# A change to a kernel

A Trainium2 kernel in Tile for eight cores. Each change is traced through the code before it is run; then its result is given, and at the end why.

## The inputs

From the reference program:

~~~python
D_MODEL = 1024
BATCH = 1
SEQ = 2048
DEPTH = 1
PLE_DIM = 256
RWKV_HEADS = 8
RWKV_HEAD_DIM = 64
RWKV_WIDTH = RWKV_HEADS * RWKV_HEAD_DIM
DECAY_LORA = 64
AAA_LORA = 64
MV_LORA = 32
GATE_LORA = 128
LNX_EPS = 64e-5
SWA_Q_HEADS = 8
SWA_KV_HEADS = 2
SWA_HEAD_DIM = 64
SWA_GROUP = SWA_Q_HEADS // SWA_KV_HEADS
SWA_WIDTH = SWA_Q_HEADS * SWA_HEAD_DIM
SWA_KV_WIDTH = SWA_KV_HEADS * SWA_HEAD_DIM
WINDOW = 128
BLOCK = 128
ATTN_SCALE = 1.0 / math.sqrt(SWA_HEAD_DIM)
REL_BUCKETS = 32
REL_MAX_DIST = 128
MIX_WIDTH = RWKV_WIDTH + SWA_WIDTH
D_FF = 4 * D_MODEL
NORM_EPS = 1e-6
RWKV_COLS = 3 * RWKV_WIDTH + DECAY_LORA + AAA_LORA + GATE_LORA
SWA_COLS = SWA_WIDTH + 2 * SWA_KV_WIDTH
IN_COLS = RWKV_COLS + SWA_COLS
kernel_name = "hymba_rwkv7_swa_sink_hybrid"
_drawn_inputs = setup_float32
def setup_float32(seed: int = 0) -> dict:
    key = jax.random.key(0)
    ks = iter(jax.random.split(key, 40))
    f32 = jnp.float32
    def nrm(shape, scale):
        return jax.random.normal(next(ks), shape, f32) * scale
    def gain(shape):
        return 1.0 + nrm(shape, 0.05)
    L, Lm1 = DEPTH, DEPTH - 1
    return {
        "x": nrm((BATCH, SEQ, D_MODEL), 1.0),
        "p": nrm((DEPTH, BATCH, SEQ, PLE_DIM), 1.0),
        "norm_mix_g": gain((L, D_MODEL)),
        "w_in": nrm((L, D_MODEL, IN_COLS), D_MODEL ** -0.5),
        "mu_shift": jax.random.uniform(next(ks), (L, RWKV_COLS), f32),
        "w0": jax.random.uniform(next(ks), (L, RWKV_WIDTH), f32, -5.0, 0.0),
        "w_up": nrm((L, DECAY_LORA, RWKV_WIDTH), 0.1),
        "a0": nrm((L, RWKV_WIDTH), 0.1),
        "a_up": nrm((L, AAA_LORA, RWKV_WIDTH), 0.5 * AAA_LORA ** -0.5),
        "g_up": nrm((L, GATE_LORA, RWKV_WIDTH), GATE_LORA ** -0.5),
        "vres_down": nrm((Lm1, D_MODEL, MV_LORA), D_MODEL ** -0.5),
        "mu_vres": jax.random.uniform(next(ks), (Lm1, MV_LORA), f32),
        "v0": 1.0 + nrm((Lm1, RWKV_WIDTH), 0.1),
        "vres_up": nrm((Lm1, MV_LORA, RWKV_WIDTH), 0.5 * MV_LORA ** -0.5),
        "k_k": 0.85 + nrm((L, RWKV_WIDTH), 0.05),
        "k_a": 1.0 + nrm((L, RWKV_WIDTH), 0.05),
        "r_k": nrm((L, RWKV_HEADS, RWKV_HEAD_DIM), 0.1),
        "lnx_g": gain((L, RWKV_WIDTH)),
        "lnx_b": nrm((L, RWKV_WIDTH), 0.01),
        "sinks": nrm((L, SWA_Q_HEADS), 1.0),
        "rel_bias": nrm((REL_BUCKETS, SWA_Q_HEADS), 0.5),
        "w_out": nrm((L, MIX_WIDTH, D_MODEL), MIX_WIDTH ** -0.5),
        "norm_mlp_g": gain((L, D_MODEL)),
        "w_ff_up": nrm((L, D_MODEL, D_FF), D_MODEL ** -0.5),
        "w_ff_down": nrm((L, D_FF, D_MODEL), D_FF ** -0.5),
        "ple_proj": nrm((L, PLE_DIM, D_MODEL), PLE_DIM ** -0.5),
        "ple_norm_g": gain((L, D_MODEL)),
        "ple_gate": nrm((L, D_MODEL, D_MODEL), D_MODEL ** -0.5),
        "final_norm_g": gain((D_MODEL,)),
    }
def setup_float32(seed=0):
    import zlib
    import numpy as np
    out = dict(_drawn_inputs(seed))
    spreads = {}
    factors = {'w_up': 3.183,
     'a0': 3.799,
     'k_k': 14.715,
     'k_a': 2.73,
     'lnx_g': 3.455,
     'lnx_b': 30.276,
     'sinks': 8.0,
     'ple_norm_g': 3.36,
     'rel_bias': 3.228}
    for name, (base, spread) in spreads.items():
        noise = np.random.default_rng([zlib.crc32(name.encode()), seed]).standard_normal(out[name].shape)
        drawn = base * np.exp(spread * noise) if base else spread * noise
        out[name] = __import__('jax').numpy.asarray(drawn.astype(out[name].dtype))
    for name, factor in factors.items():
        out[name] = (out[name] * factor).astype(out[name].dtype)
    return out
def setup_inputs():
    return {k: jnp.asarray(v).astype(jnp.bfloat16) for k, v in setup_float32(0).items()}
~~~

## The kernel

This version passes the check below. Parts that the changes do not touch are left out, as marked.

~~~python
import math
from contextlib import ExitStack
import ml_dtypes
import numpy as np
import concourse.bass as bass
from concourse import mybir
from concourse.libnrt import PhysicalAddress, get_dma_mask_from_physical, logical_to_physical_core_id
F32 = mybir.dt.float32
BF = mybir.dt.bfloat16
ACT = mybir.ActivationFunctionType
OP = mybir.AluOpType
AX = mybir.AxisListType
GROUPS = [list(range(8))]
NEG = -1.0e30
def input_shard_spec():
    return {}
def _constants():
    i = np.arange(128)
    same64 = (i[:, None] // 64) == (i[None, :] // 64)
    same16 = (i[:, None] // 16) == (i[None, :] // 16)
    ident = np.eye(128)
    center = ident - same64 / 64.0
# ... lines 23 to 28 left out
    scan = np.tile((np.arange(256) % 64 != 0) * 1.0, (128, 1))
# ... lines 30 to 44 left out
def _route(arm):
    node = arm.node_id_4 & 1
    first = arm.logical - arm.logical % 8
    phys = [logical_to_physical_core_id(first + r, node, trn_type="TRN2") for r in range(8)]
    masks = [get_dma_mask_from_physical(p, phys[0]) for p in phys]
    me = arm.logical % 8
    assert phys[me] == arm.pa.phys
    return me, phys[0], masks[me], sum(bin(m).count("1") for m in masks[1:])
def kernel(tc, ins, outs):
# ... lines 54 to 58 left out
    wd = nc.dram_tensor("relvec", [8, 384], BF, kind="Internal")
    pid = nc.sync.partition_id()
    V, S, G, PE = nc.vector, nc.scalar, nc.gpsimd, nc.tensor
# ... lines 62 to 66 left out
    ):
        pools = {}
        def bank(name="b", dt=F32, tag=None):
            tag, bufs = pools[tag or pools["tag"]]
            return pools["pool"].tile([128, 512] if dt == F32 else [128, 1024], dt, name=name, tag=tag, bufs=bufs)
        def behind(*issued):
            stack = ExitStack()
            for i in issued:
                stack.enter_context(tc.issue_after(i.ins))
            return stack
        def use(tag):
            pools["tag"] = tag
# ... lines 79 to 85 left out
        xin = kp.tile([128, 2, 1024], BF, name="xin")
        W = rp.tile([128, 2, 4, 4, 128], BF, name="W")
        BK = rp.tile([128, 4, 4, 2, 64], BF, name="BK")
        AR = rp.tile([128, 4, 4, 2, 64], BF, name="AR")
        xh = W[:, 0, 0:2].rearrange("p a c t -> p (a c t)")
        xd = ins["x"][0]
        cb = kp.tile([128, 1280], BF, name="cb")
        ident, center, ones = cb[:, 0:128], cb[:, 128:256], cb[:, 256:384]
        mmk, ndk, adk, aok, scanm, flip = cb[:, 384:512], cb[:, 512:640], cb[:, 640:768], cb[:, 768:896], cb[:, 896:1152], cb[:, 1152:1280]
        flag = kp.tile([128, 10], F32, name="flag")
        pr = kp.tile([42, 128], BF, name="pr")
        pr2 = kp.tile([16, 128], BF, name="pr2")
# ... lines 98 to 103 left out
        def row(eng, nm):
            src = ins[nm][0]
            if nm == "r_k":
                src = src.rearrange("h d -> (h d)")
            n = dict(rows)[nm]
            dst, o = (pr, off[nm]) if off[nm] < 42 else (pr2, off[nm] - 42)
            eng.dma_start(out=dst[o : o + n, :], in_=src.rearrange("(b p) -> b p", p=128))
        wtiles = [wp.tile([128, 8, 512], BF, name=f"win{i}", tag="w8k") for i in range(5)]
# ... lines 112 to 114 left out
        def load_win(gi):
            c = order[gi]
            t = wtiles[gi // 2][:, :, (gi % 2) * 256 : (gi % 2) * 256 + 256]
            nc.sync.dma_start(out=t, in_=win_d[:, :, c : c + 256])
            for half in range(2):
                wcol[c + 128 * half] = t[:, :, half * 128 : half * 128 + 128]
        lw = rp.tile([128, 2, 512], BF, name="lw")
        V.memset(lw[:], 0.0)
        gup = rp.tile([128, 512], BF, name="gup")
        hot = rp.tile([33, 384], BF, name="hot")
        rb = rp.tile([33, 8], BF, name="rb")
        snk = rp.tile([128, 8], BF, name="snk")
        pin = rp.tile([128, 2, 256], BF, name="pin")
        gple = kp.tile([128, 1024], BF, name="gple")
        gfin = kp.tile([128, 1024], BF, name="gfin")
        wple = kp.tile([128, 2, 1024], BF, name="wple")
# ... lines 131 to 164 left out
        def stream(pool, tag, src, rows_, i, bufs):
            t = pool.tile([128, 8, 512] if not rows_ else [128, 4, 1024], BF, name="wst", tag=tag, bufs=bufs)
            nc.sync.dma_start(out=t[:], in_=src[:, i * 4 : i * 4 + 4, :] if rows_ else src[:, :, i * 512 : i * 512 + 512])
            return t[:]
# ... lines 169 to 172 left out
        prm = kp.tile([128, 58], F32, name="prm")
        pb = bank("prb", BF, tag="sol")
        PE.transpose(pb[:, 0:42], pr[:], ident[0:42, 0:42])
        V.tensor_copy(out=prm[:, 0:42], in_=pb[:, 0:42])
        nhalf = kp.tile([128, 8], F32, name="nhalf")
        V.memset(nhalf[:], -0.5)
        epsc = kp.tile([128, 2], F32, name="epsc")
        V.memset(epsc[:, 0:1], 64e-5)
        V.memset(epsc[:, 1:2], 1e-6)
        def rstda(out, in_, bias):
            S.activation(out=out, in_=in_, func=ACT.Ln, bias=bias)
            return S.activation(out=out, in_=out, func=ACT.Exp, scale=-0.5)
        def rstdp(out, in_, eps):
            G.tensor_scalar(out=out, in0=in_, scalar1=eps, scalar2=None, op0=OP.add)
            G.tensor_tensor(out=out, in0=out, in1=nhalf[:, 0 : out.shape[1]], op=OP.pow)
        def par(nm, i):
            return prm[:, off[nm] + i : off[nm] + i + 1]
        if True:
            ss = kp.tile([128, 3], F32, name="ss")
            rs = kp.tile([128, 3], F32, name="rs")
            junk = BK[:, 0:2].rearrange("p a c b t -> p (a c b t)")
            dg = sp.tile([128, 3, 128], BF, name="dg")
            xs = [xh, xin[:, 0], xin[:, 1]]
            for t in (1, 2, 0):
                if t == 2:
                    jv = AR[:, 0:2].rearrange("p a c b t -> p (a c b t)")
                    V.scalar_tensor_tensor(out=jv, in0=xs[t], scalar=1.0 / 1024.0, in1=xs[t], op0=OP.mult, op1=OP.mult, accum_out=ss[:, t : t + 1])
                else:
                    S.activation(out=junk, in_=xs[t], func=ACT.Square, scale=1.0 / 32.0, accum_out=ss[:, t : t + 1])
# ... lines 202 to 205 left out
            for t in (1, 2, 0):
                V.tensor_scalar(out=dg[:, t], in0=ident, scalar1=rs[:, t : t + 1], scalar2=None, op0=OP.mult)
            hT = rp.tile([128, 8, 384], BF, name="hT")
            for k in range(8):
# ... lines 210 to 214 left out
                else:
                    V.tensor_scalar(out=hT[:, k], in0=b[:, 0:384], scalar1=par("norm_mix_g", k), scalar2=None, op0=OP.mult)
            prx = kp.tile([128, 40], F32, name="prx")
            o1 = off["mu_shift"]
            V.tensor_scalar(out=prx[:, 0:14], in0=prm[:, o1 : o1 + 14], scalar1=-1.0, scalar2=1.0, op0=OP.mult, op1=OP.add)
            o1 = off["w0"]
            V.tensor_scalar(out=prx[:, 14:22], in0=prm[:, o1 : o1 + 8], scalar1=0.5, scalar2=None, op0=OP.mult)
            o1 = off["k_a"]
            V.tensor_scalar(out=prx[:, 22:26], in0=prm[:, o1 : o1 + 4], scalar1=0.5, scalar2=None, op0=OP.mult)
            V.tensor_scalar(out=prx[:, 26:30], in0=prm[:, o1 : o1 + 4], scalar1=-0.5, scalar2=1.0, op0=OP.mult, op1=OP.add)
            rkm = rp.tile([128, 4, 128], BF, name="rkm")
            for j in range(4):
                V.tensor_scalar(out=rkm[:, j], in0=ones, scalar1=par("r_k", j), scalar2=None, op0=OP.mult)
            def proj(blk, out, tag="prep"):
                b = bank("zb", tag=tag)
                w = wcol[blk * 128]
                for k in range(8):
                    PE.matmul(b[:, 0:257], lhsT=w[:, k], rhs=hT[:, k, 127:384], start=(k == 0), stop=(k == 7))
                m = sp.tile([128, 256], BF, name="zm", bufs=2)
                S.mul(out=m[:], in_=b[:, 0:256], mul=par("mu_shift", blk))
                return V.scalar_tensor_tensor(out=out, in0=b[:, 1:257], scalar=prx[:, blk : blk + 1], in1=m[:], op0=OP.mult, op1=OP.add)
            xwa = rp.tile([128, 256], BF, name="xwa")
            xg = rp.tile([128, 256], BF, name="xg")
# ... lines 238 to 240 left out
            S.activation(out=xg[:], in_=xg[:], func=ACT.Tanh, scale=0.5)
            V.tensor_scalar(out=xg[:], in0=xg[:], scalar1=0.5, scalar2=0.5, op0=OP.mult, op1=OP.add)
            wv8 = rp.tile([8, 384], BF, name="wv8")
            b = bank("rel_b", tag="sol")
# ... lines 245 to 247 left out
            biasN = rp.tile([128, 8, 256], BF, name="biasN")
# ... lines 249 to 254 left out
            vT = rp.tile([128, 4, 256], BF, name="vT")
            Pend = rp.tile([128, 4, 4], F32, name="Pend")
            E = rp.tile([128, 4, 256], BF, name="E")
            Fb = rp.tile([128, 4, 256], BF, name="Fb")
            GR = rp.tile([128, 4, 4, 2, 64], BF, name="GR")
            GT, Rf = GR[:, :, :, 0, :], GR[:, :, :, 1, :]
            BKT = rp.tile([128, 4, 4, 128], BF, name="BKT")
            UV = rp.tile([128, 2, 4, 4, 64], BF, name="UV")
            idp = rp.tile([128, 4, 4, 64], BF, name="idp")
            Rg = rp.tile([128, 4, 256], BF, name="Rg")
            Z = rp.tile([128, 5, 4, 128], BF, name="Z")
            XK = rp.tile([128, 4, 4, 128], BF, name="XK")
            zero = rp.tile([128, 512], BF, name="zero")
# ... lines 268 to 271 left out
            idr = rp.tile([128, 4, 64], BF, name="idr")
# ... lines 273 to 276 left out
            NDt = [sp.tile([128, 4, 128], BF, name=f"ND{c}") for c in range(4)]
            ABt = [sp.tile([128, 4, 128], BF, name=f"AB{c}") for c in range(4)]
            PPt = [sp.tile([128, 256], BF, name=f"PP{c}") for c in range(2)]
# ... lines 280 to 284 left out
            def ch(ap):
                return ap.rearrange("p (c t) -> p c t", c=4)
            def m4(out, lhsT, rhs, start=True, stop=True):
                for c in range(4):
                    PE.matmul(out[:, c * 128 : c * 128 + 128], lhsT=lhsT[:, c], rhs=rhs[:, c], start=start, stop=stop, skip_group_check=True)
            def v4(b):
                return b[:].rearrange("p (j t) -> p j t", j=4)
            cnt = [0]
            def evict(out, in_):
                cnt[0] += 1
                if cnt[0] % 2:
                    V.tensor_copy(out=out, in_=in_)
                else:
                    S.copy(out=out, in_=in_)
# ... lines 299 to 301 left out
            D4t = [sp.tile([128, 4, 128], BF, name=f"D4{c}") for c in range(4)]
            for c in range(4):
                G.memset(D4t[c][:], 0.0)
            def sol(name):
                return sp.tile([128, 4, 128], BF, name=name, tag=tags[name], bufs=4)
# ... lines 307 to 321 left out
            def cstep(j, name, lhsT, rhs, add=None, block=None):
# ... lines 323 to 329 left out
                t = None if block is not None else sp.tile([128, 4, 64], BF, name=name, tag="c" + name, bufs=4)[:]
# ... lines 331 to 340 left out
            def prep_a(j):
                def tt(name, dt=BF):
                    return sp.tile([128, 256], dt, name=name, bufs=4 if name in ("rT", "kT") else 2)
                rT, kT, taT, Pc, Pi, kn, k2, tmp, tmp2 = (tt(n) for n in ("rT", "kT", "taT", "Pc", "Pi", "kn", "k2", "tmp", "tmp2"))
                sq = k2
                th, L = tt("th", F32), tt("L", F32)
                Pp = PPt[j % 2]
# ... lines 348 to 357 left out
                c2 = 0.5 * math.exp(-0.5)
                G.tensor_scalar(out=th[:], in0=th[:], scalar1=1.0, scalar2=-c2, op0=OP.add, op1=OP.mult)
                V.tensor_tensor_scan(out=L[:], data0=scanm, data1=th[:], initial=0.0, op0=OP.mult, op1=OP.add)
                S.activation(out=Pc[:], in_=L[:], func=ACT.Exp)
                S.activation(out=Pi[:], in_=L[:], func=ACT.Exp, scale=-1.0)
                S.activation(out=ch(Pp[:])[:, :, 1:64], in_=ch(L[:])[:, :, 0:63], func=ACT.Exp)
                S.activation(out=Pend[:, j], in_=ch(L[:])[:, :, 63], func=ACT.Exp)
                S.activation(out=sq[:], in_=kT[:], func=ACT.Square, scale=par("k_k", j))
                bs = bank("ss_b")
                rf = sp.tile([128, 4], F32, name="rnf", bufs=2)
                rnb = sp.tile([128, 4], BF, name="rnb", bufs=2)
                for tb in range(2):
                    PE.matmul(bs[:, tb * 2 : tb * 2 + 2], lhsT=sq[:, tb * 128 : tb * 128 + 128], rhs=ones[:, 0:128:64], start=True, stop=True, skip_group_check=True)
                V.tensor_scalar(out=rf[:], in0=bs[:, 0:4], scalar1=1e-24, scalar2=None, op0=OP.max)
                G.tensor_tensor(out=rnb[:], in0=rf[:], in1=nhalf[:, 0:4], op=OP.pow)
                rn2 = sp.tile([128, 4, 64], BF, name="rn2", bufs=2)
                G.tensor_copy(out=rn2[:], in_=rnb[:].unsqueeze(2).to_broadcast([128, 4, 64]))
                S.activation(out=tmp[:], in_=taT[:], func=ACT.Identity, scale=prx[:, 22 + j : 23 + j], bias=prx[:, 26 + j : 27 + j])
                V.tensor_scalar(out=tmp2[:], in0=taT[:], scalar1=-0.5, scalar2=-0.5, op0=OP.mult, op1=OP.add)
                return rT, kT, Pc, Pi, kn, k2, tmp, tmp2, rn2, Pp
            def prep_b(j, st):
# ... lines 379 to 381 left out
                for tb in range(2):
                    PE.matmul(bn[:, tb * 128 : tb * 128 + 128], lhsT=rn2[:, tb * 2 : tb * 2 + 2].rearrange("p a t -> p (a t)"), rhs=ident, start=True, stop=True, skip_group_check=True)
                V.scalar_tensor_tensor(out=kn[:], in0=kT[:], scalar=par("k_k", j), in1=bn[:, 0:256], op0=OP.mult, op1=OP.mult)
                V.tensor_mul(out=k2[:], in0=kT[:], in1=tmp[:])
                V.tensor_mul(out=AR[:, j, :, 0, :], in0=ch(kn[:]), in1=ch(Pp[:]))
# ... lines 387 to 398 left out
                S.mul(out=E[:, j], in_=bg[:, 0:256], mul=par("lnx_g", j))
                V.scalar_tensor_tensor(out=Fb[:, j], in0=bv[:], scalar=par("lnx_b", j), in1=bg[:, 0:256], op0=OP.add, op1=OP.mult)
            def front(j):
                ND, AB = NDt[j], ABt[j]
# ... lines 403 to 407 left out
                bkp = sp.tile([128, 4, 128], BF, name="bkp", bufs=2)
# ... lines 409 to 415 left out
                D1 = sp.tile([128, 4, 64], BF, name="D1", bufs=4)
# ... lines 417 to 433 left out
                AD, AO = sol("AD")[:], sol("AO")[:]
# ... lines 435 to 437 left out
            def x0(j, m):
                bx = bank("x0_b", tag=("sol", "prep")[j % 2])
                for c in range(4):
                    for h in range(2):
                        q = half[h]
                        PE.matmul(bx[q, c * 128 : c * 128 + 64], lhsT=AR[:, j, c, 0, :], rhs=ident[:, q], start=True, stop=True, skip_group_check=True)
                        PE.matmul(bx[q, c * 128 + 64 : c * 128 + 128], lhsT=W[:, h, j, c, 0:64], rhs=UV[:, h, j, c, :], start=True, stop=True, skip_group_check=True)
                m["X0"] = sol("X0")[:]
                (S.copy if j % 2 else V.tensor_copy)(out=m["X0"], in_=v4(bx))
# ... lines 447 to 470 left out
            biasP = rp.tile([128, 8, 128], BF, name="biasP")
# ... lines 472 to 498 left out
            qT = rp.tile([128, 4, 256], BF, name="qT")
            kTT = rp.tile([128, 2, 384], BF, name="kTT")
            va = rp.tile([128, 3, 2, 64], BF, name="va")
# ... lines 502 to 522 left out
            LZ = xp.tile([128, 4, 4, 64], BF, name="LZ")
            snd = xp.tile([128, 4, 128], BF, name="snd")
            allz = xp.tile([128, 8, 4, 128], BF, name="allz")
            nmx = rp.tile([128, 2, 2, 4], F32, name="nmx")
            nsk = rp.tile([128, 2, 4], F32, name="nsk")
            esk = rp.tile([128, 2, 2, 4], F32, name="esk")
            den = rp.tile([128, 2, 2, 4], F32, name="den")
            swT = kp.tile([128, 4, 256], BF, name="swT")
            Sp = xp.tile([128, 8, 4, 64], BF, name="Sp")
            S0 = xp.tile([128, 4, 64], BF, name="S0")
            V.tensor_scalar(out=nsk[:], in0=snk[:].rearrange("p (j h) -> p h j", h=2), scalar1=-1.0, scalar2=None, op0=OP.mult)
            def local_states():
                for c2 in range(2):
                    b = bank("lz_b", tag="sol")
                    for i in range(2):
                        for j in range(4):
                            for h in range(2):
                                q = half[h]
                                col = i * 256 + j * 64
                                PE.matmul(b[q, col : col + 64], lhsT=BKT[:, j, c2 * 2 + i, q], rhs=UV[:, h, j, c2 * 2 + i, :], start=True, stop=True, skip_group_check=True)
                    evict(LZ[:, c2 * 2 : c2 * 2 + 2], b[:].rearrange("p (c j t) -> p c j t", c=2, j=4))
# ... lines 544 to 576 left out
            def maxes(tb, jj, hs=(0, 1)):
                js = slice(jj * 2, jj * 2 + 2)
                for h in hs:
                    m, k = nmx[:, tb, h, js], nsk[:, h, js]
                    V.tensor_reduce(out=m, in_=lgs[tb, jj][h][:].rearrange("p (j t) -> p j t", j=2), axis=AX.X, op=OP.max, negate=True)
                    V.tensor_tensor(out=m, in0=m, in1=k, op=OP.min)
                    V.tensor_sub(out=esk[:, tb, h, js], in0=m, in1=k)
            def exps(tb, jj, hs=(0, 1)):
                js = slice(jj * 2, jj * 2 + 2)
                if hs[0] == 0:
                    Ps[tb, jj] = rp.tile([128, 2, 2, 256], BF, name="P", bufs=3)
                for h in hs:
                    for i in range(2):
                        j = jj * 2 + i
                        S.activation(out=Ps[tb, jj][:, h, i], in_=lgs[tb, jj][h][:, i * 256 : i * 256 + 256], func=ACT.Exp, bias=nmx[:, tb, h, j : j + 1], accum_out=den[:, tb, h, j : j + 1])
                S.activation(out=esk[:, tb, hs[0] : hs[-1] + 1, js], in_=esk[:, tb, hs[0] : hs[-1] + 1, js], func=ACT.Exp)
            def scales(tb, jj, hs=(0, 1)):
                js = slice(jj * 2, jj * 2 + 2)
                P = Ps[tb, jj]
                d = den[:, tb, hs[0] : hs[-1] + 1, js]
                V.tensor_add(out=d, in0=d, in1=esk[:, tb, hs[0] : hs[-1] + 1, js])
                V.reciprocal(out=d, in_=d)
                for h in hs:
                    for i in range(2):
                        j = jj * 2 + i
                        (G if i and tb == jj else V).tensor_scalar(out=P[:, h, i], in0=P[:, h, i], scalar1=den[:, tb, h, j : j + 1], scalar2=None, op0=OP.mult)
            def turn(tb, jj):
                P = Ps[tb, jj]
                b = bank("pt_b", BF, tag="sol")
                b4 = b[:].rearrange("p (k h i t) -> p k h i t", k=2, h=2, i=2)
                for h in range(2):
                    for i in range(2):
                        for kb in range(2):
                            PE.transpose(b4[:, kb, h, i], P[:, h, i, kb * 128 : kb * 128 + 128], ident)
                PT = PTs[tb, jj] = rp.tile([128, 2, 512], BF, name="PT", bufs=3)
                (S.copy if tb or jj else V.tensor_copy)(out=PT[:].rearrange("p k t -> p (k t)"), in_=b[:])
            def pv(tb):
                b = bank("pv_b", tag=("swa", "sol")[tb])
                for jj in range(2):
                    for h in range(2):
                        for kb in range(2):
                            PE.matmul(b[half[h], jj * 256 : jj * 256 + 256], lhsT=va[:, tb + kb, jj, :], rhs=PTs[tb, jj][:, kb, h * 256 : h * 256 + 256], start=(kb == 0), stop=(kb == 1), skip_group_check=True)
                (S.copy if tb else V.tensor_copy)(out=swT[:, :, tb * 128 : tb * 128 + 128], in_=v4(b))
            Y = []
            def local_outputs(h):
                Y.append(bank(("yE", "yO")[h], tag="prep"))
                PE.matmul(Y[h][:], lhsT=zero[:, 0:128], rhs=zero[:], start=True, stop=False, skip_group_check=True)
                for c in range(4):
                    t0 = (c % 2) * 64
                    for j in range(4):
                        col = (c // 2) * 256 + j * 64
                        PE.matmul(Y[h][t0 : t0 + 64, col : col + 64], lhsT=W[:, h, j, c, 64:128], rhs=UV[:, h, j, c, :], start=False, stop=False, skip_group_check=True)
            def state_outputs(c):
                t0 = (c % 2) * 64
                for j in range(4):
                    for h in range(2):
                        q = half[h]
                        col = (c // 2) * 256 + j * 64
                        PE.matmul(Y[h][t0 : t0 + 64, col : col + 64], lhsT=Rf[q, j, c, :], rhs=Z[q, c, j, 0:64], start=False, stop=False, skip_group_check=True)
            pq = []
            def carry_queries():
                for c in range(1, 4):
                    for h, j, b in zigzag:
                        q = half[h]
                        o = c * 128 + (j % 2) * 64
                        PE.matmul(pq[b][q, o : o + 64], lhsT=Z[q, c, j, 64:128], rhs=Rf[q, j, c, :], start=True, stop=True, skip_group_check=True)
                for b in range(2):
                    dst = Rg[:, 2 * b : 2 * b + 2, 64:256].rearrange("p j (c t) -> p c j t", c=3)
                    (S.copy if b else V.tensor_copy)(out=dst, in_=pq[b][:, 128:512].rearrange("p (c j t) -> p c j t", c=3, j=2))
            def prefix(r):
# ... lines 647 to 654 left out
                def half_state(b):
                    return pq[b][:, 0:128].rearrange("p (j t) -> p j t", j=2)
                if r == 6:
                    last = [V.scalar_tensor_tensor(out=S0[:, 2 * b : 2 * b + 2], in0=half_state(b), scalar=flag[:, 3 + r : 4 + r], in1=S0[:, 2 * b : 2 * b + 2], op0=OP.mult, op1=OP.add) for b in range(2)]
                    return behind(last[1])
                last = [(S.copy if b else V.tensor_copy)(out=Sp[:, r + 1, 2 * b : 2 * b + 2], in_=half_state(b)) for b in range(2)]
                if r == 1:
                    G.tensor_scalar(out=S0[:], in0=allz[:, 0, :, 0:64], scalar1=flag[:, 3:4], scalar2=None, op0=OP.mult)
                if r < 4:
                    Sf = xp.tile([128, 4, 64], BF, name="Sf", bufs=2)
                    G.tensor_scalar(out=Sf[:], in0=Sp[:, r + 1], scalar1=flag[:, 3 + r : 4 + r], scalar2=None, op0=OP.mult)
                    G.tensor_add(out=S0[:], in0=S0[:], in1=Sf[:])
                else:
                    V.scalar_tensor_tensor(out=S0[:], in0=Sp[:, r + 1], scalar=flag[:, 3 + r : 4 + r], in1=S0[:], op0=OP.mult, op1=OP.add)
                return behind(*last)
            def carried_outputs():
                for tb in range(2):
                    for j in range(4):
                        for h in range(2):
                            q = half[h]
                            col = tb * 256 + j * 64
                            if tb:
                                PE.matmul(Y[h][:, col : col + 64], lhsT=Rg[q, j, 128:256], rhs=S0[q, j, :], start=False, stop=True, skip_group_check=True)
                            else:
                                PE.matmul(Y[h][0:64, col : col + 64], lhsT=Rf[q, j, 0, :], rhs=S0[q, j, :], start=False, stop=True, skip_group_check=True)
                                PE.matmul(Y[h][64:128, col : col + 64], lhsT=Rg[q, j, 64:128], rhs=S0[q, j, :], start=False, stop=True, skip_group_check=True)
            yT = kp.tile([128, 4, 256], BF, name="yT")
            yhs = {}
            vss = {}
            def y_view(tb, h):
                return Y[h][:, tb * 256 : tb * 256 + 256].rearrange("p (j t) -> p j t", j=4)
            def variance(tb):
                sqy = xp.tile([128, 2, 4, 64], F32, name="sqy", bufs=2)
                vs = vss[tb] = xp.tile([128, 2, 4], F32, name="vs", bufs=2)
                for h in range(2):
                    S.activation(out=sqy[:, h], in_=y_view(tb, h), func=ACT.Square, scale=0.125)
                for h in range(2):
                    V.tensor_reduce(out=vs[:, h], in_=sqy[:, h], axis=AX.X, op=OP.add)
            def norm(tb):
                vs = vss[tb]
                vsf = vs[:].rearrange("p h j -> p (h j)")
                rstda(vsf, vsf, epsc[:, 0:1])
                yhs[tb] = xp.tile([128, 4, 2, 64], BF, name="yh", bufs=2)
                for h in range(2):
                    V.tensor_mul(out=yhs[tb][:, :, h, :], in0=y_view(tb, h), in1=vs[:, h].unsqueeze(2).to_broadcast([128, 4, 64]))
            def gate(tb):
                b = bank("yt_b", BF, tag="sol")
                for j in range(4):
                    PE.transpose(b[:, j * 128 : j * 128 + 128], yhs[tb][:, j].rearrange("p h d -> p (h d)"), ident)
                tsl = slice(tb * 128, tb * 128 + 128)
                V.tensor_mul(out=yT[:, :, tsl], in0=b[:, 0:512].rearrange("p (j t) -> p j t", j=4), in1=E[:, :, tsl])
                V.tensor_add(out=yT[:, :, tsl], in0=yT[:, :, tsl], in1=Fb[:, :, tsl])
            x1 = xp.tile([128, 2, 1024], BF, name="x1")
            uT = xp.tile([128, 8, 256], BF, name="uT")
            sc = xp.tile([128, 8], F32, name="sc")
            jk = xp.tile([128, 1024], BF, name="jk")
            ep = xp.tile([128, 2, 1024], BF, name="ep")
            er = xp.tile([128, 2, 1024], BF, name="er")
            pT = xp.tile([128, 2, 2, 128], BF, name="pT")
            def embed_in():
                for tb in range(2):
                    b = bank("pT_b", BF, tag="swa")
                    for k in range(2):
                        PE.transpose(b[:, k * 128 : k * 128 + 128], pin[:, tb, k * 128 : k * 128 + 128], ident)
                    V.tensor_copy(out=pT[:, tb], in_=b[:, 0:256].rearrange("p (k t) -> p k t", k=2))
            eb = {}
            def embed(tb, ns=(0, 1)):
                for n in ns:
                    b = eb[tb, n] = bank("e_b", tag="prep")
                    for k in range(2):
                        PE.matmul(b[:], lhsT=pT[:, tb, k], rhs=wple[:, k, n * 512 : n * 512 + 512], start=(k == 0), stop=(k == 1))
            def embed_out():
                while eb:
                    (tb, n), b = eb.popitem()
                    V.tensor_copy(out=er[:, tb, n * 512 : n * 512 + 512], in_=b[:])
            def embed_norm(tb):
                es = sc[:, 4 + tb : 5 + tb]
                S.activation(out=jk[:], in_=er[:, tb], func=ACT.Square, scale=1.0 / 32.0, accum_out=es)
                rstdp(es, es, 1e-6)
                G.tensor_scalar(out=es, in0=es, scalar1=0.5, scalar2=None, op0=OP.mult)
                for n in range(2):
                    V.scalar_tensor_tensor(out=ep[:, tb, n * 512 : n * 512 + 512], in0=er[:, tb, n * 512 : n * 512 + 512], scalar=es, in1=gple[:, n * 512 : n * 512 + 512], op0=OP.mult, op1=OP.mult)
            ob = {}
            def add_x(tb, n):
                b = ob[tb, n] = bank("o_b", tag=(("swa", "swa"), ("prep", "sol"))[tb][n])
                PE.matmul(b[:], lhsT=ident, rhs=xin[:, tb, n * 512 : n * 512 + 512], start=True, stop=False)
            def warm(n):
                for _ in range(n):
                    PE.matmul(Y[0][:], lhsT=zero[:, 0:128], rhs=zero[:], start=False, stop=False, skip_group_check=True)
            def outproj(part, tb, ns=(0, 1)):
                tsl = slice(tb * 128, tb * 128 + 128)
                for n in ns:
                    b = ob[tb, n]
                    for k in range(4):
                        src = (yT if part else swT)[:, k, tsl]
                        PE.matmul(b[:], lhsT=src, rhs=wout[n][:, k if part else k + 4], start=False, stop=(part == 1 and k == 3))
            dgx = xp.tile([128, 2, 128], BF, name="dgx")
            def residual(tb):
                for n in range(2):
                    S.activation(out=jk[:, 0:512], in_=ob[tb, n][:], func=ACT.Square, scale=1.0 / 32.0, accum_out=sc[:, tb * 2 + n : tb * 2 + n + 1])
                    V.tensor_copy(out=x1[:, tb, n * 512 : n * 512 + 512], in_=ob[tb, n][:])
                s0 = sc[:, tb * 2 : tb * 2 + 1]
                G.tensor_scalar(out=s0, in0=s0, scalar1=1e-6, scalar2=None, op0=OP.add)
                rstda(s0, s0, sc[:, tb * 2 + 1 : tb * 2 + 2])
                V.tensor_scalar(out=dgx[:, tb], in0=ident, scalar1=s0, scalar2=None, op0=OP.mult)
            def normed(tb):
                tsl = slice(tb * 128, tb * 128 + 128)
                gm = prm[:, off["norm_mlp_g"] : off["norm_mlp_g"] + 8]
                for i in range(2):
                    b = bank("ut_b", tag="sol")
                    for k in range(4):
                        kk = i * 4 + k
                        PE.matmul(b[:, k * 128 : k * 128 + 128], lhsT=x1[:, tb, kk * 128 : kk * 128 + 128], rhs=dgx[:, tb], start=True, stop=True, skip_group_check=True)
                    if i == 0:
                        a = V.tensor_mul(out=uT[:, 0:4, tsl], in0=b[:].rearrange("p (k t) -> p k t", k=4), in1=gm[:, 0:4].unsqueeze(2).to_broadcast([128, 4, 128]))
                    else:
                        for k in range(4):
                            c = S.mul(out=uT[:, 4 + k, tsl], in_=b[:, k * 128 : k * 128 + 128], mul=gm[:, 4 + k : 5 + k])
                return behind(a, c)
            embed_in()
            with tc.manual_schedule(engines={mybir.EngineType.PE}):
                local_states()
                chain(0)
                logits(0, 0)
                maxes(0, 0)
                chain(1)
                logits(0, 1)
                maxes(0, 1)
                chain(2)
                local_outputs(0)
                chain(3)
                with tc.collective(replica_groups=GROUPS, shared_outs=[allz[:]], sems=1) as cc:
                    (recv,) = cc.sems
                    inc = cc.remote_dma_broadcast_einops(allz[:].rearrange("p r j t -> p r (j t)"), snd[:].rearrange("p j t -> p (j t)"), remote_sem=recv, repeat="R p f -> S p R f")
                    cc.wait_inc(recv, inc, acquire=[allz[:]])
                exps(0, 0)
                scales(0, 0)
                logits(1, 0)
                maxes(1, 0)
                pq.extend(bank("pq", tag="sol") for h in range(2))
                carry_queries()
                exps(0, 1)
                scales(0, 1)
                turn(0, 0)
                logits(1, 1)
                exps(1, 0)
                warm(1)
                with prefix(1):
                    turn(0, 1)
                    maxes(1, 1, (0,))
                with prefix(2):
                    add_x(0, 0)
                    maxes(1, 1, (1,))
                    exps(1, 1, (0,))
                with prefix(3):
                    pv(0)
                    scales(1, 0)
                    exps(1, 1, (1,))
                with prefix(4):
                    add_x(0, 1)
                with prefix(5):
                    local_outputs(1)
                with prefix(6):
                    turn(1, 0)
                    for c in range(1, 4):
                        state_outputs(c)
                    scales(1, 1)
                carried_outputs()
                variance(0)
                variance(1)
                norm(0)
                norm(1)
                outproj(0, 0, (0,))
                turn(1, 1)
                outproj(0, 0, (1,))
                add_x(1, 0)
                gate(0)
                gate(1)
                pv(1)
                add_x(1, 1)
                outproj(1, 0, (0,))
                outproj(1, 0, (1,))
                residual(0)
                outproj(0, 1)
                outproj(1, 1)
                residual(1)
                normed(0)
                embed(0)
            with normed(1):
                embed_out()
                embed_norm(0)
        rwx.close()
        with tc.sbuf_pool(name="ff", bufs=1, reuse_waits="tile") as fp:
            wup += [stream(fp, "wB", wup_d, False, i, 5) for i in range(3, 8)]
            wdn = [stream(fp, "wB", wdn_d, True, i, 5) for i in range(2)]
            wdn += [stream(wp, "w8k", wdn_d, True, i, 5) for i in range(2, 7)]
            wdn += [stream(fp, "wB", wdn_d, True, 7, 5)]
            wgate = [stream(fp, "wB", wg_d, False, i, 5) for i in range(2)]
            hid = fp.tile([128, 32, 256], BF, name="hid")
            for f2 in range(16):
                if f2 == 5:
                    embed(1)
                    embed_out()
                b = bank("up_b", tag=("sol", "swa")[f2 % 2])
                for i in range(2):
                    f = f2 * 2 + i
                    for t0, t1 in ((0, 128), (128, 256)) if f2 < 4 else ((0, 256),):
                        for k in range(8):
                            PE.matmul(b[:, i * 256 + t0 : i * 256 + t1], lhsT=wup[f // 4][:, k, (f % 4) * 128 : (f % 4) * 128 + 128], rhs=uT[:, k, t0:t1], start=(k == 0), stop=(k == 7), skip_group_check=True)
                r = fp.tile([128, 512], BF, name="relu", bufs=3)
                S.activation(out=r[:], in_=b[:], func=ACT.Relu)
                V.tensor_mul(out=hid[:, f2 * 2 : f2 * 2 + 2].rearrange("p a t -> p (a t)"), in0=r[:], in1=r[:])
            embed_norm(1)
            outd = outs[0][0].rearrange("(r t p) f -> t p r f", r=8, p=128)
            def down(tb, n, mid=None):
                a = bank("dn_b", tag="prep")
                for f in range(32):
                    if f == 12 and mid is not None:
                        mid()
                    PE.matmul(a[:], lhsT=hid[:, f, tb * 128 : tb * 128 + 128], rhs=wdn[f // 4][:, f % 4, n * 512 : n * 512 + 512], start=(f == 0), stop=(f == 31))
                return a
            def tail(tb):
                x2 = fp.tile([128, 1024], F32, name="x2")
                x2b = fp.tile([128, 1024], BF, name="x2b")
                x2T = fp.tile([128, 8, 128], BF, name="x2T")
                blocks = [(i * 256, i * 256 + 256) for i in range(4)]
                gb = [bank("gate_b", tag=t) for t in ("swa", "swa", "sol", "prep")]
                def gates(k0, which):
                    for i in which:
                        lo, hi = blocks[i]
                        for k in range(k0, k0 + 4):
                            PE.matmul(gb[i][:, 0 : hi - lo], lhsT=x2T[:, k], rhs=wgate[lo // 512][:, k, lo % 512 : lo % 512 + hi - lo], start=(k == 0), stop=(k == 7))
                def transposed(n, acc):
                    nsl = slice(n * 512, n * 512 + 512)
                    V.tensor_add(out=x2b[:, nsl], in0=acc[:], in1=x1[:, tb, nsl])
                    b = bank("x2t_b", BF, tag="sol")
                    for k in range(4):
                        PE.transpose(b[:, k * 128 : k * 128 + 128], x2b[:, n * 512 + k * 128 : n * 512 + k * 128 + 128], ident)
                    S.copy(out=x2T[:, n * 4 : n * 4 + 4], in_=b[:, 0:512].rearrange("p (k t) -> p k t", k=4))
                    V.tensor_add(out=x2[:, nsl], in0=acc[:], in1=x1[:, tb, nsl])
                acc = down(tb, 0)
                acc = down(tb, 1, lambda: transposed(0, acc))
                gates(0, [0, 1])
                transposed(1, acc)
                gates(0, [2, 3])
                gt = fp.tile([128, 1024], BF, name="gt")
                xg3 = fp.tile([128, 512], BF, name="xg3")
                fin = fp.tile([128, 1024], BF, name="fin", bufs=2)
                sq = xp.tile([128, 5], F32, name="sq", bufs=2)
                s0 = sq[:, 4:5]
                for i, (lo, hi) in enumerate(blocks):
                    nsl = slice(lo, hi)
                    g = gb[i][:, 0 : hi - lo]
                    gates(4, [i])
                    S.activation(out=gt[:, nsl], in_=g, func=ACT.Tanh, scale=0.5)
                    V.scalar_tensor_tensor(out=gt[:, nsl], in0=gt[:, nsl], scalar=1.0, in1=ep[:, tb, nsl], op0=OP.add, op1=OP.mult)
                    V.tensor_add(out=x2[:, nsl], in0=x2[:, nsl], in1=gt[:, nsl])
                    S.activation(out=jk[:, nsl], in_=x2[:, nsl], func=ACT.Square, scale=1.0 / 32.0, accum_out=sq[:, i : i + 1])
                    if i == 0:
                        G.tensor_scalar(out=s0, in0=sq[:, 0:1], scalar1=1e-6, scalar2=None, op0=OP.add)
                    elif i < 3:
                        G.tensor_add(out=s0, in0=s0, in1=sq[:, i : i + 1])
                    if i < 2:
                        G.tensor_mul(out=xg3[:, nsl], in0=x2[:, nsl], in1=gfin[:, nsl])
                G.tensor_add(out=s0, in0=s0, in1=sq[:, 3:4])
                G.tensor_tensor(out=s0, in0=s0, in1=nhalf[:, 0:1], op=OP.pow)
                S.mul(out=fin[:, 0:512], in_=xg3[:], mul=s0)
                for lo, hi in blocks[2:]:
                    V.scalar_tensor_tensor(out=fin[:, lo:hi], in0=x2[:, lo:hi], scalar=s0, in1=gfin[:, lo:hi], op0=OP.mult, op1=OP.mult)
                n = (2, 4)[tb]
                sems = cc.sems[0:2] if tb == 0 else cc.sems[2:6]
                csl = [slice(i * 1024 // n, (i + 1) * 1024 // n) for i in ((0, 1), (2, 0, 1, 3))[tb]]
                for arm in tc.SwitchCoreId([mybir.EngineType.Pool], n=512):
                    me, root, mask, total = _route(arm)
                    if me == 0:
                        if tb == 0:
                            cc.wait_entry_barrier(synchronizes=[every[0][:], every[1][:]])
                        for i in range(n):
                            cc.wait_inc(sems[i], total, acquire=[every[tb][:, :, csl[i]]])
                    else:
                        for i in range(n):
                            cc.remote_dma(every[tb][:, me - 1, csl[i]], fin[:, csl[i]], remote_sem=sems[i], pid=PhysicalAddress.from_phys(root).pnc, routing_id=arm.pa.rid, dma_engine_mask=mask)
                with tc.If(pid == 0):
                    nc.sync.dma_start(out=outd[tb][:, 0], in_=fin[:])
                    for i in range(n):
                        nc.sync.dma_start(out=outd[tb][:, 1:8, csl[i]], in_=every[tb][:, :, csl[i]])
            every = [fp.tile([128, 7, 1024], BF, name=f"every{tb}") for tb in range(2)]
            with tc.collective(replica_groups=GROUPS, shared_outs=[every[0][:], every[1][:]], sems=6) as cc:
                tail(0)
                tail(1)
~~~

## The check

Each version is built for the chip and then run in the instruction-level simulator with its race detector on. The run must end, and the outputs must be finite and agree with the reference within bounds. A version can fail by a data race, a semaphore race, a deadlock, NaN or inf, wrong values, a read of memory that it has not written, or a refusal by the build. The simulator fills memory that was never written with NaN and refuses most reads of bytes that still belong to an earlier tile. Tile gives a tile its slot at its first write; tiles of one tag take their slots in the order in which the code first writes them, while other ready work may be reordered; a deadlock over slots is found when the kernel is built.

## Change 1, to the kernel above

~~~diff
--- before.py
+++ after.py
@@ -876,6 +876,8 @@
             def tail(tb):
                 x2 = fp.tile([128, 1024], F32, name="x2")
                 x2b = fp.tile([128, 1024], BF, name="x2b")
+                x1e = fp.tile([128, 1024], F32, name="x1e")
+                G.tensor_add(out=x1e[:], in0=x1[:, tb], in1=ep[:, tb])
                 x2T = fp.tile([128, 8, 128], BF, name="x2T")
                 blocks = [(i * 256, i * 256 + 256) for i in range(4)]
                 gb = [bank("gate_b", tag=t) for t in ("swa", "swa", "sol", "prep")]
@@ -891,7 +893,7 @@
                     for k in range(4):
                         PE.transpose(b[:, k * 128 : k * 128 + 128], x2b[:, n * 512 + k * 128 : n * 512 + k * 128 + 128], ident)
                     S.copy(out=x2T[:, n * 4 : n * 4 + 4], in_=b[:, 0:512].rearrange("p (k t) -> p k t", k=4))
-                    V.tensor_add(out=x2[:, nsl], in0=acc[:], in1=x1[:, tb, nsl])
+                    V.tensor_add(out=x2[:, nsl], in0=acc[:], in1=x1e[:, nsl])
                 acc = down(tb, 0)
                 acc = down(tb, 1, lambda: transposed(0, acc))
                 gates(0, [0, 1])
@@ -907,7 +909,7 @@
                     g = gb[i][:, 0 : hi - lo]
                     gates(4, [i])
                     S.activation(out=gt[:, nsl], in_=g, func=ACT.Tanh, scale=0.5)
-                    V.scalar_tensor_tensor(out=gt[:, nsl], in0=gt[:, nsl], scalar=1.0, in1=ep[:, tb, nsl], op0=OP.add, op1=OP.mult)
+                    V.tensor_mul(out=gt[:, nsl], in0=gt[:, nsl], in1=ep[:, tb, nsl])
                     V.tensor_add(out=x2[:, nsl], in0=x2[:, nsl], in1=gt[:, nsl])
                     S.activation(out=jk[:, nsl], in_=x2[:, nsl], func=ACT.Square, scale=1.0 / 32.0, accum_out=sq[:, i : i + 1])
                     if i == 0:
@@ -916,8 +918,7 @@
                         G.tensor_add(out=s0, in0=s0, in1=sq[:, i : i + 1])
                     if i < 2:
                         G.tensor_mul(out=xg3[:, nsl], in0=x2[:, nsl], in1=gfin[:, nsl])
-                G.tensor_add(out=s0, in0=s0, in1=sq[:, 3:4])
-                G.tensor_tensor(out=s0, in0=s0, in1=nhalf[:, 0:1], op=OP.pow)
+                G.tensor_scalar(out=s0, in0=sq[:, 3:4], scalar1=s0, scalar2=-0.5, op0=OP.add, op1=OP.pow)
                 S.mul(out=fin[:, 0:512], in_=xg3[:], mul=s0)
                 for lo, hi in blocks[2:]:
                     V.scalar_tensor_tensor(out=fin[:, lo:hi], in0=x2[:, lo:hi], scalar=s0, in1=gfin[:, lo:hi], op0=OP.mult, op1=OP.mult)
~~~

### Trace

1. Hunks in order.
 - `x1e`, a new F32 [128, 1024] tile of pool `fp` (default bufs 1, own tag), is written by `G.tensor_add` from `x1[:, tb]` and `ep[:, tb]`.
 - The second add in `transposed` reads `x1e[:, nsl]` instead of `x1[:, tb, nsl]`.
 - The gate step `(gt + 1) * ep` becomes `gt * ep`.
 - Two GpSimd instructions on `s0` become one `tensor_scalar` with pointer `s0`, immediate -0.5, ops add then pow.
 - No PSUM tag, bank or semaphore is named.

2. Does `x1e` fit? Pools that look live under `fp` are summed in bytes per partition, small tiles rounded to 32.
 - `kp`: xin 4096, cb 2560, flag 64, pr and pr2 512, gple and gfin 4096, wple 4096, prm 256, nhalf/epsc/ss/rs 128, prx 160, swT and yT 4096: 20064.
 - `xp`: LZ 2048, snd 1024, allz 8192, Sp 4096, S0 512, Sf 1024, sqy 4096, vs 64, yh 2048, x1 4096, uT 4096, sc 32, jk 2048, ep 4096, er 4096, pT 1024, dgx 512, sq 64: 43168.
 - `wp`: tag w8k, five slots of 8192: 40960.
 - `fp` before: wB 40960, hid 16384, relu 3072, x2 4096, x2b 2048, x2T 2048, gt 2048, xg3 1024, fin 4096, every 28672: 104448.
 - The total is 208640. The Trainium skill's page on SBUF gives about 208 KiB usable. With 4096 more the total is 212736, leaving about 100 bytes.
 This takes `rwx.close()` to free `rp`, and `sp` to be free by then; the pool openings are left out, as are lines that could hold further small `kp` or `xp` tiles. The printed sum fits, narrowly.

3. Who writes the operands of `x1e`? `residual(tb)` writes both halves of `x1[:, tb]` with `V.tensor_copy(out=x1[:, tb, ...])`. `embed_norm(0)` writes both halves of `ep[:, 0]` before the `ff` pool, and `embed_norm(1)` writes `ep[:, 1]` after the f2 loop, before `tail`. All 1024 columns exist for tb=0 and tb=1, in SBUF, so GpSimd may read them. Output F32 from bf16 inputs is an ordinary elementwise add. Closed.

4. Does a slot wait cycle arise? First trip: `x1e` is written on GpSimd, then read on VectorE by `transposed(0, acc)` inside `down(0, 1)` and by `transposed(1, acc)`. Second trip: the GpSimd write needs the slot, whose last readers are those two VectorE adds of tb=0. They need `acc` from PE and the first `x1e`, neither of which depends on the second write. The tb=0 sends depend on tb=0 work, not on the second write. Core 0's Pool waits for incoming sends; each peer's send depends on its own tb=0 work. No cycle.

5. Is the lambda right? `acc = down(tb, 1, lambda: transposed(0, acc))` calls the lambda at f == 12, before reassignment, so `acc` is still the n=0 bank. `x1e[:, 0:512]` pairs with columns 0:512, and the later call takes 512:1024. VectorE has one PSUM input, `acc`, and one SBUF input, `x1e`: legal.

6. Do the values agree? Before: x2 = acc + x1 + (t + 1)·ep. After: x2 = acc + (x1 + ep) + t·ep. Equal algebraically; `x1e` is F32 and `x2` is F32. Does the gate's input take the extra ep? `x2b` is still `acc[:] + x1[:, tb, nsl]`, and `x2T` comes from `x2b`, so the gate logits are unchanged. The reads of `x2` by Square, `xg3` and the last multiply follow `V.tensor_add(out=x2..., in1=gt)`. Blocks 0 and 3 touch columns 0:256 and 768:1024 consistently. Rounding of `gt` to bf16 applies to t·ep, no larger than before. Closed.

7. Is the `s0` reduction whole? i=0: s0 = sq0 + 1e-6; i=1 and i=2 add sq1, sq2; i=3 adds nothing in the loop. The new line takes in0 = sq3, adds pointer s0, raises to -0.5: the same value, positive base, so no NaN. `scalar1=s0` is [128, 1] F32. Output overlays the pointer, at one element per partition, so the scalar has to be read before that element is made. Removed dependency: the intermediate write and the read of `nhalf`; the sq3 accumulator still comes before through the data dependence, and Tile orders GpSimd after ScalarE.

8. Is pow as `op1` of a GpSimd `tensor_scalar` accepted? The kernel runs `G.tensor_tensor` with `OP.pow` and `G.tensor_scalar` with add then mult; the Trainium skill does not say that the combined form is barred. This remains a small unknown.

9. Weighing: no ordering, value or first-write fault was found. The riskiest new access is the 4 KiB `x1e` write; its reads close on `in1=x1e[:, nsl]` after the full write, and the printed byte total closes with about 100 bytes spare. A build refusal for space or for the fused pow is the main remaining danger. The forecast is a pass.

Verdict before the run: it passes the check (chance of passing: 70 in 100).

### Result

The version was refused by the build.

~~~text
AssertionError: tensor_scalar on nc.gpsimd: op0=add and op1=pow must each be one of bypass, add, subtract, mult, max, min, is_equal, is_gt, is_ge, is_le, is_lt, the Pool engine's TENSOR_SCALAR op set (neuron-cc: NCC_IXCG966 "Instruction engine check failed (Pool)"; a bit-vector op pair is a Vector-engine-only form there, NCC_IBIR766). not_equal and the bit-vector ops run on nc.vector.tensor_scalar; divide, pow, mod and abs_max on neither engine's tensor_scalar
~~~

## Trying a fix

Step 8 left this open as "a small unknown". The message settles it: op1=pow, in `G.tensor_scalar(out=s0, in0=sq[:, 3:4], scalar1=s0, scalar2=-0.5, op0=OP.add, op1=OP.pow)`, is outside the Pool engine's TENSOR_SCALAR op set, and neither engine's tensor_scalar takes pow. The repair needs pow through `tensor_tensor`, with `nhalf` as exponent.

~~~diff
--- before.py
+++ after.py
@@ -919,5 +919,6 @@
                     if i < 2:
                         G.tensor_mul(out=xg3[:, nsl], in0=x2[:, nsl], in1=gfin[:, nsl])
-                G.tensor_scalar(out=s0, in0=sq[:, 3:4], scalar1=s0, scalar2=-0.5, op0=OP.add, op1=OP.pow)
+                G.tensor_add(out=s0, in0=s0, in1=sq[:, 3:4])
+                G.tensor_tensor(out=s0, in0=s0, in1=nhalf[:, 0:1], op=OP.pow)
                 S.mul(out=fin[:, 0:512], in_=xg3[:], mul=s0)
                 for lo, hi in blocks[2:]:
~~~

The two restored lines are forms that the passing kernel already built, so the refusal over pow should go. The hoisted `x1e` add and the shorter gate step stay. The remaining risk is space: the trace's printed sum leaves about 100 bytes per partition after the 4096 of `x1e`, and a left-out small tile could exceed that. Values and ordering look sound, so a second refusal, by the allocator, is the main danger. Chance of passing: 72 in 100.

The patched version passed the check.

The run confirms that the build accepts the restored pair and that `x1e` fits and the outputs stay within bounds; the patched version was not run on a chip. The patch cures the fault for the check and adds no order beyond the earlier kernel's. It gives up the fused `s0` step, one part of the change. The `x1e` add and the shorter gate step stay, though no run tested either alone.

## Why change 1 failed

The rule is the build's own, stated in the message: both ALU ops of a GpSimd `tensor_scalar` must belong to that instruction's set. Moving the line to `V` would be refused as well. The values of `sq` and `s0`, the pointer operand and the `x1e` hunks play no part. Before the change, `G.tensor_add` did the add and `G.tensor_tensor` took its exponent from `nhalf`, so no `tensor_scalar` carried the power.

On a chip. The build refuses this version, so no program exists and nothing reaches a chip.

The trace in hindsight. Step 8 reached the right line and asked the right question, then left it open. It set `pow` in `tensor_tensor` and add with mult in `tensor_scalar` beside the new form, but neither is evidence for `pow` in `tensor_scalar`, which is a different instruction.

The printed code pointed the other way. `rstdp` performs a `G.tensor_scalar` add followed by `G.tensor_tensor(..., op=OP.pow)`, and `nhalf` is a whole tile filled by `V.memset(nhalf[:], -0.5)` to supply a constant exponent. Every `pow` printed in the kernel before the change goes through `tensor_tensor`. That suggests that the immediate form is not available, though the list itself appears only in the message.

Step 9 put the space total beside the fused `pow` as a main danger; the patched version keeps `x1e` and passes, so space was not the fault. Step 7 checked the arithmetic, the overlaid pointer and the ordering, not whether the form is accepted; its arithmetic holds.

Two other statements of the trace are false, though neither bears on the refusal. Step 4 says that core 0's Pool waits for incoming sends. As called here, `cc.wait_inc` only declares the count and holds no engine; later accesses of the buffers in `acquire=` wait for it. Step 6 says that the rounding of `gt` is no larger than before. Where the tanh is below -0.5, t·ep is larger in size than (t + 1)·ep, so its rounding can be larger there; the patched version keeps this product and stayed within the bounds.

To carry over. When a change puts an ALU op into a `tensor_scalar`, by fusing or otherwise, check that op against the op set of that instruction on that engine; `pow` accepted in `tensor_tensor` says nothing about `tensor_scalar`.
